# A change to a kernel

A Trainium2 kernel in raw Bass. Each change is traced through the code before it is run; then its result is given, and at the end why.

## The inputs

From the reference program:

~~~python
D_MODEL = 1024
BATCH = 1
SEQ = 256
DEPTH = 2
N_CONV_LAYERS = DEPTH // 2
N_MLA_LAYERS = DEPTH - N_CONV_LAYERS
CONV_WIDTH = 3
V_HEAD_DIM = 128
N_HEADS = D_MODEL // V_HEAD_DIM
QK_NOPE_DIM = 128
QK_ROPE_DIM = 64
KV_LORA_RANK = D_MODEL // 4
Q_LORA_RANK = 3 * D_MODEL // 8
D_FF = -(-8 * D_MODEL // (3 * 256)) * 256
ROPE_THETA = 10000.0
RMS_EPS = 1e-6
Q_BLOCK = 128
DEPTH_2 = 1
EPS = 1e-6
GRID_W = 64
D_MIX = D_MODEL
GLA_HEADS = 4
GLA_DK = 64
GLA_DV = 128
GLA_KEY_WIDTH = GLA_HEADS * GLA_DK
GLA_WIDTH = GLA_HEADS * GLA_DV
GLA_GATE_RANK = 16
GLA_GATE_NORM = 16.0
GLA_CHUNK = 64
ATT_HEADS = 8
ATT_KV_HEADS = 2
ATT_HEAD_DIM = 64
ATT_WIDTH = ATT_HEADS * ATT_HEAD_DIM
ATT_KV_WIDTH = ATT_KV_HEADS * ATT_HEAD_DIM
N_GROUPS = 8
EXPERTS_PER_GROUP = 8
N_EXPERTS = N_GROUPS * EXPERTS_PER_GROUP
TOP_K = 2
D_EXPERT = 512
MOE_BLOCK = 128
D_IN = 2336
_drawn_inputs = setup_inputs
def setup_inputs(seed=0):
    out = dict(first_inputs(seed))
    for name, value in second_inputs(seed + 1).items():
        if name != "x":
            out[name + "_2"] = value
    return out
def setup_inputs(seed=0):
    import zlib
    import numpy as np
    out = dict(_drawn_inputs(seed))
    spreads = {}
    factors = {'conv_ffn_norm_g': 3.571,
     'kv_norm_g': 6.471,
     'kv_latent_norm_g': 5.748,
     'mla_norm_g': 8.0,
     'mla_q_norm_g': 8.0,
     'mla_ffn_norm_g': 3.34,
     'gla_up_fwd_bias_2': 3.766,
     'gla_up_bwd_bias_2': 4.036,
     'gla_out_gain_2': 4.461,
     'q_norm_gain_2': 3.543,
     'k_norm_gain_2': 4.444,
     'att_out_gain_2': 4.831,
     'norm2_gain_2': 2.947,
     'b_group_2': 8.0,
     'b_expert_2': 7.219,
     'final_gain_2': 2.826}
    for name, (base, spread) in spreads.items():
        noise = np.random.default_rng([zlib.crc32(name.encode()), seed]).standard_normal(out[name].shape)
        drawn = base * np.exp(spread * noise) if base else spread * noise
        out[name] = __import__('jax').numpy.asarray(drawn.astype(out[name].dtype))
    for name, factor in factors.items():
        out[name] = (out[name] * factor).astype(out[name].dtype)
    return out
~~~

## The kernel

This version passes the check below. Parts that the changes do not touch are left out, as marked.

~~~python
import concourse.bass as bass
from concourse import mybir
import numpy as np
F32 = mybir.dt.float32
F32R = mybir.dt.float32r
I32 = mybir.dt.int32
U32 = mybir.dt.uint32
ALU = mybir.AluOpType
ACT = mybir.ActivationFunctionType
AX = mybir.AxisListType.X
P = 128
T = 256
TT = T // P
D = 1024
# ... lines 15 to 29 left out
NE = NG * EPG
DE = 512
CAP = 32
QUAD = P // CAP
BIG_NEG = -3.0e38
UNIT = 2048
# ... lines 36 to 73 left out
        at, n = CONST[name]
# ... lines 75 to 86 left out
    for tt in range(TT):
# ... lines 88 to 90 left out
        at = CONST["ax_cos"][0] + 32 * tt
        c[:, at:at + 32] = np.cos(ang)
        at = CONST["ax_sin"][0] + 32 * tt
# ... lines 94 to 98 left out
def program(nc, a, consts_d, out):
    sems, chained = {}, {}
    def s(name):
        name = chained.get(name, name)
        if name not in sems:
            sems[name] = nc.alloc_semaphore(name)
        return sems[name]
# ... lines 106 to 133 left out
    def mark(name, n):
        sem, base = stages.get(name, (name, 0))
        return s(sem), base + n
# ... lines 137 to 145 left out
    late_consts, frow = (nc.alloc_sbuf_tensor_at(name, [P, D], F32, offset=behind + 4 * D * q) for q, name in enumerate(("late_consts", "frow")))
# ... lines 147 to 167 left out
    at = nc.lookup_mloc(x_slots).addr
    xS_hi, xS_lo, xT_hi, xT_lo = (nc.alloc_sbuf_tensor_at(name, [P, KD, T], F32R, offset=at + 4 * UNIT * q)
                                  for q, name in enumerate(("xS_hi", "xS_lo", "xT_hi", "xT_lo")))
    WORK = 14336
    work = sb("work", [P, WORK])
    h = sb("h", [P, TT, D])
    small = sb("small", [P, 248])
# ... lines 175 to 180 left out
    ps = nc.alloc_psum_tensor("ps", [P, 8, 512], F32)
# ... lines 182 to 185 left out
        at, n = CONST[name]
# ... lines 187 to 190 left out
    def wk(at, n):
        assert at + n <= WORK
        return work[:, at:at + n]
    def bank(b, n=512, at=0):
        return ps[:, b, at:at + n]
    def num(u, i=None):
        return u if i is None else i * RAW + u
    def load(sp, u, unit, i=None):
# ... lines 199 to 208 left out
    def pair_hi(act, q):
        u = U_WOUT + q
        act.wait_ge(s(f"raw_full{u % RAW}"), 16 * (u // RAW + 1))
        act.activation(pair_part(q, 0)[0], pair_part(q, 1)[1], ACT.Copy).then_inc(s("hi_done"), 1)
# ... lines 213 to 216 left out
    def split_hi(act, u, n, i=None):
# ... lines 218 to 221 left out
        act.activation(w_split[:, u % SPLIT, 0, 0:n], raw[:, u % RAW, 0:n], ACT.Copy).then_inc(s("hi_done"), 1)
# ... lines 223 to 228 left out
        at = slice(n * half, n * half + n)
        dve.wait_ge(s("hi_done"), u + 1)
        return dve.tensor_tensor(w_split[:, u % SPLIT, 1, at], raw[:, u % RAW, at], w_split[:, u % SPLIT, 0, at].bitcast(F32), ALU.subtract)
    def first_hi(act):
        half = UNIT // 2
        act.wait_ge(s("first_half"), 16)
        act.activation(w_split[:, 0, 0, 0:half], raw[:, 0, 0:half], ACT.Copy).then_inc(s("first_hi"), 1)
        act.wait_ge(s("raw_full0"), 16)
        act.activation(w_split[:, 0, 0, half:UNIT], raw[:, 0, half:UNIT], ACT.Copy).then_inc(s("hi_done"), 1)
    def first_lo(dve):
        half = UNIT // 2
# ... lines 240 to 275 left out
    def by_token(pe, u, outs, x, chunks, k, c, n, first, last_unit, cols=None, i=None, between=None, ready=None, tiles=range(TT)):
        unit_ready(pe, u, i)
        hi, lo = weights(u, k, c)
        for tt in tiles:
# ... lines 280 to 297 left out
        for tt in range(TT):
# ... lines 299 to 342 left out
    SQ = (2048, 8448)
    def square(act, tag, q, tt):
# ... lines 345 to 348 left out
        act.activation(wk(SQ[tag == "n2"], D), x, ACT.Square, accum_out=small[:, tt:tt + 1]).then_inc(s("all_ssq"), 1)
    def norm_act(act, tag, after):
        for tt in range(TT):
# ... lines 352 to 355 left out
        pool.tensor_tensor(small[:, 4 + tt:5 + tt], small[:, 2 + tt:3 + tt], const("half")[:, 0:1], ALU.pow).then_inc(s("all_rstd"), 1)
    def norm_pool(pool, tag):
        for tt in range(TT):
# ... lines 359 to 366 left out
        for tt in range(TT):
# ... lines 368 to 370 left out
        for tt in range(TT):
# ... lines 372 to 376 left out
    def turn_rows(pe, prev, tag, tt, ks):
        pe.wait_ge(*mark(f"{prev}_h", 1 if tt == 0 else 2 + ks[0] // 4))
# ... lines 379 to 385 left out
        for ks in (range(4), range(4, KD)):
# ... lines 387 to 407 left out
    def both_rstd_pool(pool, tag, at=4):
        pool.wait_ge(*mark(f"{tag}_mean", 1))
        pool.tensor_tensor(small[:, at:at + 2], small[:, 2:4], const("half")[:, 0:1].broadcast_to([P, 2]), ALU.pow).then_inc(s("all_rstd"), 1)
# ... lines 411 to 413 left out
        for tt in range(TT):
# ... lines 415 to 418 left out
        for tt in range(TT):
# ... lines 420 to 426 left out
    def operand_act(act, tag, psum_tag, banks, gain, dst, first=0, at=0, also=None):
# ... lines 428 to 435 left out
    def operand_dve(dve, tag, banks, gain, dst, first=0):
# ... lines 437 to 445 left out
    FIRST_ROWS = [("conv_norm", "conv_norm_g"), ("conv_w", "conv_w")]
# ... lines 447 to 453 left out
    def parameter_columns(pe, part, b):
# ... lines 455 to 459 left out
        pe.transpose(bank(b, n), work[0:n, ROW_AT + P * part:ROW_AT + P * part + P], ident[0:n, 0:n]).then_inc(s("pcol_T"), 1)
# ... lines 461 to 463 left out
    CONV_ORDER = (1, 2, 0)
# ... lines 465 to 494 left out
        last = by_token(pe, u, ACC, (aT_hi[:, j % 2], aT_lo[:, j % 2]), [0, 1], 2, D, 512, False, j == JC - 1,
                        between=first_rows(pe, "cv", "ffn1") if j == JC - 1 else None)
        last.then_inc(s("used"), 1)
    def conv_act(act):
# ... lines 499 to 504 left out
        for j in range(JC):
# ... lines 506 to 515 left out
            act.activation(wk(CV, 512), bank(conv_bank(j, 0)), ACT.Copy).then_inc(s("cv_c"), 1)
# ... lines 517 to 586 left out
    def ffn_pe(pe, n, base):
        t = f"ffn{n}"
        prev, after = (("cv", "mla"), ("mla", "n1"))[n - 1]
# ... lines 590 to 598 left out
        def down(u, slot_j, jj, i=None, last_block=False):
            pe.wait_ge(s(f"{t}_alo"), jj)
            last = by_token(pe, u, ACC, (aT_hi[:, slot_j], aT_lo[:, slot_j]), [0, 1], 2, D, 512, False, last_block, i=i,
                            between=first_rows(pe, t, after) if last_block else None)
            last.then_inc(s("used"), 1)
# ... lines 604 to 680 left out
        for first, count, width in groups:
# ... lines 682 to 698 left out
    def rope_tables_dve(dve):
# ... lines 700 to 704 left out
        for tt in range(TT):
# ... lines 706 to 716 left out
        dve.tensor_scalar(ang, ang, -1.0, float(np.pi / 2), ALU.mult, ALU.add).then_inc(s("angles"), 1)
# ... lines 718 to 836 left out
        for tt in range(TT):
# ... lines 838 to 845 left out
        for half in range(2):
# ... lines 847 to 869 left out
    def mla_act(act):
# ... lines 871 to 876 left out
        def latent_squares(units, b, n, at):
# ... lines 878 to 881 left out
            last.then_inc(s("all_ssq"), 1)
# ... lines 883 to 891 left out
        def queries_read(done, first, heads, b):
            act.wait_ge(*done)
            act.activation(wk(QN + T * first, T * heads), ps[:, b:b + heads // 2, :].rearrange("p b n -> p (b n)"), ACT.Copy).then_inc(s("qn_read"), 1)
        def keys_read(q, b):
            act.wait_ge(s("keys"), q + 1)
            act.activation(wk(KN + 1024 * q, 1024), ps[:, b:b + 2, :].rearrange("p b n -> p (b n)"), ACT.Copy).then_inc(s("kn_read"), 1)
        def rotated_read(half):
            act.wait_ge(s("qpe_T"), half + 1)
            act.activation(wk(QPT + 512 * half, 512), bank(half), ACT.Copy).then_inc(s("qpt"), 1)
        def head(t):
# ... lines 902 to 910 left out
            if 1 <= t <= HEADS:
# ... lines 912 to 915 left out
                act.activation(wk(PT + 384 * (v % 2), 384), bank(2, 384), ACT.Copy).then_inc(s("pt_read"), 1)
            if t >= 2:
                v = t - 2
                act.wait_ge(s("att"), v + 1)
                act.activation(xT_hi[:, v, :], bank(3, T, T * (v % 2)), ACT.Copy).then_inc(s("at_hi"), 1)
# ... lines 921 to 924 left out
        act.activation(wk(KPT, T), bank(3, T), ACT.Copy).then_inc(s("kpt"), 1)
# ... lines 926 to 928 left out
        for half in range(2):
# ... lines 930 to 947 left out
    def mla_dve(dve):
# ... lines 949 to 957 left out
        for tt in range(TT):
# ... lines 959 to 966 left out
        for tt in range(TT):
# ... lines 968 to 972 left out
        for tt in range(TT):
# ... lines 974 to 977 left out
        def rotate(b):
# ... lines 979 to 981 left out
            dve.sem_inc(s("qpe"), 1)
# ... lines 983 to 1038 left out
    def end1_dve(dve):
# ... lines 1040 to 1044 left out
        for tt in range(TT):
            dve.tensor_tensor(h[:, tt, :], h[:, tt, :], wk(GROW, D), ALU.mult).then_inc(s("gained"), 1)
# ... lines 1047 to 1051 left out
        for tt in range(TT):
# ... lines 1053 to 1056 left out
    def end1_act(act):
# ... lines 1058 to 1061 left out
        for tt in range(TT):
            act.wait_ge(s("gained"), tt + 1)
            act.activation(wk(D * tt, D), h[:, tt, :], ACT.Square, accum_out=small[:, 6 + tt:7 + tt]).then_inc(s("all_ssq"), 1)
# ... lines 1065 to 1067 left out
        pool.tensor_tensor(small[:, 24:26], small[:, 22:24], const("half")[:, 0:1].broadcast_to([P, 2]), ALU.pow).then_inc(s("all_rstd"), 1)
# ... lines 1069 to 1117 left out
        for tt in range(TT):
# ... lines 1119 to 1122 left out
    def gla_scores_pe(pe):
        pe.wait_ge(*mark("qe_ke", 1))
        pe.wait_ge(*mark("sg_read", 1))
        for d in range(2):
            for n in range(NCH):
                for r in range(2):
                    for par in range(2):
                        rows = slice(64 * par, 64 * par + 64)
# ... lines 1131 to 1144 left out
    def gla_kv_pe(pe):
        pe.wait_ge(*mark("klt", 1))
        for odd in (1, 0):
            if not odd:
                pe.wait_ge(*mark("masked", 1))
            for d, n in ((d, n) for d in range(2) for n in range(NCH) if n % 2 == odd and n != (NCH - 1, 0)[d]):
                rows = slice(64 * (n % 2), 64 * (n % 2) + 64)
# ... lines 1152 to 1162 left out
        for tt in range(TT):
# ... lines 1164 to 1168 left out
    def gla_past_pe(pe):
        for n in range(NCH):
            half = slice(64 * (n % 2), 64 * (n % 2) + 64)
            for r in range(2):
                for par in range(2):
                    rows = slice(64 * par, 64 * par + 64)
# ... lines 1175 to 1183 left out
        for tt in range(TT):
# ... lines 1185 to 1191 left out
    def win_act(act):
# ... lines 1193 to 1197 left out
        for tt in range(TT):
            for r in range(2):
                dst = wk(QK + 640 * tt, 512).rearrange("p (i r c) -> p i r c", r=2, c=AD)[:, :, r, :]
                act.activation(dst, bank(4 + tt, 256, 256 * r).rearrange("p (i c) -> p i c", c=AD), ACT.Copy, scale=row_scale(tt))
            act.activation(wk(QK + 640 * tt + 512, P), bank(7, P, 256 * tt), ACT.Copy, scale=row_scale(tt))
            last = act.activation(wk(AV + P * tt, P), bank(7, P, 256 * tt + P), ACT.Copy, scale=row_scale(tt))
# ... lines 1204 to 1213 left out
        act_step(act, act.activation(blk(5), blk(3), ACT.Exp, scale=-1.0))
# ... lines 1215 to 1218 left out
        for tt in range(TT):
            last = act.activation(wk(SG + 512 * tt, 512), bank(6 + tt), ACT.Silu, scale=row_scale(tt))
# ... lines 1221 to 1223 left out
        act.activation(xw(QT, 1024), ps[:, 0:2, :].rearrange("p b n -> p (b n)"), ACT.Copy)
        act.wait_ge(*mark("akT", 1))
        act.activation(wk(KT, T), bank(2, T), ACT.Copy).then_inc(s("akt"), 1)
        act.wait_ge(*mark("d1d3", 1))
        act.activation(blk(4), blk(2), ACT.Exp).then_inc(s("e"), 1)
        act.activation(blk(6), blk(2), ACT.Exp, scale=-1.0).then_inc(s("e"), 1)
# ... lines 1230 to 1233 left out
        for tt in range(TT):
            last = act.activation(wk(GV + 512 * tt, 512), bank(4 + tt), ACT.Copy, scale=row_scale(tt))
# ... lines 1236 to 1238 left out
    def qk_squares_dve(dve):
        parts = [(A[5], 0, 1024), (A[6], 1024, 256)]
        dve.wait_ge(*mark("qk_read", 1))
        for at, first, n in parts:
            last = dve.tensor_tensor(wk(at, n), wk(QK + first, n), wk(QK + first, n), ALU.mult)
        last.then_inc(s("qk_squared"), 1)
        dve.wait_ge(s("qk_squared"), 1)
        for at, first, n in parts:
            last = dve.tensor_reduce(small[:, 88 + first // AD:88 + (first + n) // AD],
# ... lines 1248 to 1272 left out
        for tt in range(TT):
# ... lines 1274 to 1278 left out
        for tt in range(TT):
# ... lines 1280 to 1286 left out
    def win_dve(dve):
# ... lines 1288 to 1296 left out
        dve.tensor_tensor(work[0:16, ZT:ZT + 512].rearrange("p (z t) -> p z t", z=2), ps[0:16, 6, :].rearrange("p (z t) -> p z t", z=2),
# ... lines 1298 to 1305 left out
        dve.tensor_tensor(wk(GQ, 1024).rearrange("p (q t) -> p q t", q=4), ps[:, 2:4, :].rearrange("p b (q t) -> p (b q) t", q=2),
# ... lines 1307 to 1349 left out
    def gla_masked_dve(dve):
        dve.wait_ge(s("mask_room"), 1)
        dve.wait_ge(*mark("gscores", 1))
        for d in range(2):
            for half in range(2):
                rows = slice(64 * half, 64 * half + 64)
                at = CONST["keep_b" if d else "keep_f"][0]
                mask = cst[rows, at:at + 64].bitcast(U32)[:, None, :].broadcast_to([64, 4, 64])
                for par in range(2):
                    dst = work[rows, A[(3, 7)[d]]:A[(3, 7)[d]] + 1024].rearrange("p (g c) -> p g c", c=2 * P)[:, :, par * P + 64 * half:par * P + 64 * half + 64]
                    src = ps[rows, 6 + par, 256 * d:256 * d + 256].rearrange("p (g c) -> p g c", c=64)
                    last = dve.copy_predicated(dst, mask, src)
        last.then_inc(s("masked"), 1)
    def gla_states_dve(dve):
# ... lines 1364 to 1367 left out
        for q in range(3):
            for d in range(2):
                n = q + 1 if d == 0 else 2 - q
                m = n - 1 if d == 0 else n + 1
                for r in range(2):
# ... lines 1373 to 1375 left out
                    else:
                        prev = wk(A[(5, 8)[d]] + 256 * (m - 1 if d == 0 else m) + DV * r, DV)
                        at = A[2] + 512 * d + T * r + CH * m + LAST[d]
                        last = dve.scalar_tensor_tensor(dst, prev, work[:, at:at + 1], added(d, m, r), ALU.mult, ALU.add)
# ... lines 1380 to 1385 left out
        for tt in range(TT):
# ... lines 1387 to 1397 left out
    def gqa_pe(pe):
        def scores(t):
            c, par = slot(t)
            rows = slice(64 * par, 64 * par + 64)
            for tt in range(TT):
                last = pe.matmul(bank(t % 2, T, T * tt), xw(QT, 1024)[rows, T * c + P * tt:T * c + P * tt + P],
                                 work[rows, KT:KT + T], start=True, stop=True, skip_group_check=True)
# ... lines 1405 to 1412 left out
        def weighted(v):
# ... lines 1414 to 1416 left out
            for tt in range(TT):
                for kk in range(TT):
                    last = pe.matmul(bank(O_BANK, AD, T * tt + AD * (v % 4)), xw(PT2 + 512 * (v % 2) + T * kk + P * tt, P),
                                     wk(AV + P * kk + AD * (v // 4), AD), start=kk == 0, stop=kk == 1, skip_group_check=True)
# ... lines 1421 to 1424 left out
        def part_out(q, tt, part):
            unit_ready(pe, U_WOUT + q)
            hi, lo = weights(U_WOUT + q, 2, D)
            cs = slice(512 * part, 512 * part + 512)
            for i, ch in enumerate((2 * q, 2 * q + 1)):
                last = passes(pe, ACC[tt][part], oT[0][:, ch, tt * P:(tt + 1) * P], oT[1][:, ch, tt * P:(tt + 1) * P],
# ... lines 1431 to 1477 left out
        for tt in range(TT):
# ... lines 1479 to 1481 left out
    def gqa_act(act):
        for t in range(AH + 1):
            if t < AH:
# ... lines 1485 to 1488 left out
                for tt in range(TT):
                    last = act.activation(xw(PB2 + 512 * (t % 2) + T * tt, T), bank(t % 2, T, T * tt), ACT.Exp,
                                          bias=small[:, m + tt:m + tt + 1], scale=AD ** -0.5,
                                          accum_out=small[:, m + 2 + tt:m + 3 + tt])
                last.then_inc(s("aexps"), 1)
            if t == 4:
                act.wait_ge(*mark("past", 1))
                act.activation(blk(0), ps[:, 6:8, :].rearrange("p b n -> p (b n)"), ACT.Copy).then_inc(s("past_read"), 1)
            if t >= 1:
# ... lines 1498 to 1501 left out
                act.activation(xw(PT2 + 512 * (v % 2), 512), bank(P_BANK), ACT.Copy).then_inc(s("apt_read"), 1)
            if t >= 7:
                pair_hi(act, t - 6)
            if t == 1:
                act.wait_ge(*mark("kl_T", 1))
                act.activation(blk(6), ps[:, 4:6, :].rearrange("p b n -> p (b n)"), ACT.Copy).then_inc(s("klt"), 1)
            if t == 4:
                for tt in range(TT):
                    act.wait_ge(*mark("osum", tt + 1))
                    for q in range(4 * tt, 4 * tt + 4):
                        last = act.activation(wk(A[2] + P * q, P), wk(OSUM + P * q, P), ACT.Square, accum_out=small[:, 64 + q:65 + q])
                    last.then_inc(s("all_ssq"), 1)
# ... lines 1514 to 1516 left out
        for tt in range(TT):
            last = act.activation(wk(A[2] + 512 * tt, 512), xw(OA + 512 * tt, 512), ACT.Square, accum_out=small[:, 164 + tt:165 + tt])
        last.then_inc(s("all_ssq"), 1)
        operand_act(act, "mo", "on_T", [(ON_BANK, 2), (ON_BANK + 1, 2)], lambda k: col("att_out", k), oT, first=4)
    def gqa_dve(dve):
# ... lines 1522 to 1565 left out
        for tt in range(TT):
            last = dve.tensor_scalar(xw(ON + 512 * tt, 512), xw(OA + 512 * tt, 512), small[:, 168 + tt:169 + tt], None, ALU.mult)
        last.then_inc(s("on"), 1)
        operand_dve(dve, "mo", [(ON_BANK, 2), (ON_BANK + 1, 2)], lambda k: col("att_out", k), oT, first=4)
# ... lines 1570 to 1574 left out
    GU, SI, AT, YS, ST = 8448, 8704, 8832, 9088, 9600
    N2 = 0
    BLK = D // QUAD
    xstat = wk(XSTAT, 1024).rearrange("p (k m) -> p k m", m=P)
    astat = [wk(AT + 128 * b, 128).rearrange("p (c j m) -> p c j m", c=2, m=CAP) for b in range(2)]
    RANK_BANK, COUNT_BANK = (0, 2), 2
    N2_SUM, N2_MEAN = 4, 6
    def residual(pe, parts):
        for j in parts:
            for tt in range(TT):
                pe.matmul(bank(4 + j, BLK, BLK * tt), ident, h[:, tt, BLK * j:BLK * j + BLK], start=tt == 0, stop=True, skip_group_check=True)
    def first_gather(pe, tt):
        pe.wait_ge(s(("sel_first", "sel")[tt]), 1)
        for half, b in enumerate((3, 1)):
            for k in range(4 * half, 4 * half + 4):
                last = pe.matmul(bank(b, P, (k % 4) * P), h[:, tt, P * k:P * k + P], sel[:, tt, :],
                                 start=tt == k % 4 == 0, stop=tt == 1, skip_group_check=True)
            if tt:
                last.then_inc(s(("x_first", "x_second")[half]), 1)
    def router_pe(pe):
        def logits(tt):
            for k in range(KD):
# ... lines 1597 to 1600 left out
                last = pe.matmul(bank(4 + tt, NG + NE), wk(XT2 + T * k + P * tt, P), wr[:, k, :], start=k == 0, stop=k == KD - 1,
                                 skip_group_check=True)
# ... lines 1603 to 1612 left out
        pe.matmul(bank(RANK_BANK[0], NE), const("before"), a0, start=True, stop=True, skip_group_check=True).then_inc(s("ranks"), 1)
        pe.matmul(bank(RANK_BANK[1], NE), const("ones"), a0, start=True, stop=False, skip_group_check=True)
# ... lines 1615 to 1618 left out
        pe.matmul(bank(RANK_BANK[1], NE), const("before"), a1, start=False, stop=True, skip_group_check=True).then_inc(s("ranks"), 1)
        residual(pe, (0,))
    def x_half(act, quad):
        act.wait_ge(s("x_first"), quad + 1)
        for k in range(4):
            last = act.activation(xstat[:, k, :], bank(3, P, P * k), ACT.Copy, scale=col("norm2", k))
        last.then_inc(s("xa"), 1)
    def router_act(act):
        def squares(tt):
# ... lines 1628 to 1630 left out
            act.activation(wk(SQ[1], D), h[:, tt, :], ACT.Square, accum_out=tiny[:, N2_SUM + tt:N2_SUM + tt + 1]).then_inc(s("all_ssq"), 1)
        def turned(tt, b):
            act.wait_ge(*mark("n2_T", 4 * tt + b + 1))
            for q in range(2):
                last = act.activation(wk(XT2 + 512 * b + T * q + P * tt, P), bank(b, P, T * q + P * tt), ACT.Copy, scale=col("norm2", 2 * b + q))
# ... lines 1636 to 1644 left out
        for tt in range(TT):
            m = 40 * tt
            act.wait_ge(s("gmax"), tt + 1)
            act.activation(wk(TMP + 16 * tt, NG), wk(LG + 72 * tt, NG), ACT.Exp, bias=small[:, m + 8:m + 9],
                           accum_out=small[:, m + 9:m + 10]).then_inc(s("gsum"), 1)
        for tt in range(TT):
# ... lines 1651 to 1653 left out
    def router_dve(dve):
        def add_part(q):
# ... lines 1656 to 1660 left out
            src = ps[:, 4 + 2 * tt + at // 512:4 + 2 * tt + (at + n) // 512, :].rearrange("p b n -> p (b n)")
# ... lines 1662 to 1667 left out
        def mean(tt):
            dve.wait_ge(*mark("n2_ssq", tt + 1))
            dve.tensor_scalar(tiny[:, N2_MEAN + tt:N2_MEAN + tt + 1], tiny[:, N2_SUM + tt:N2_SUM + tt + 1], 1.0 / D, EPS, ALU.mult, ALU.add)\
                .then_inc(s("all_mean"), 1)
# ... lines 1672 to 1675 left out
        mean(0)
        add_part(2)
        turned(1, 1)
        mean(1)
# ... lines 1680 to 1710 left out
        def first_select(tt):
# ... lines 1712 to 1714 left out
            dve.tensor_tensor(sel[:, tt, :].rearrange("p (j m) -> p j m", j=QUAD), iota[:, None, 1:CAP + 1].broadcast_to([P, QUAD, CAP]),
                              wk(RANK + NE * tt, QUAD)[:, :, None].broadcast_to([P, QUAD, CAP]), ALU.is_equal)\
# ... lines 1717 to 1725 left out
    def by_tile(at, n=1):
        return small[:, 0:80].rearrange("p (t c) -> p t c", c=40)[:, :, at:at + n]
    def choices_dve(dve):
# ... lines 1729 to 1735 left out
        for tt in range(TT):
            last = dve.tensor_scalar(wk(GATE + NE * tt, NE), wk(ONE + 128 * tt, NE), by_tile(36)[:, tt, :], None, ALU.mult)
        dve_step(dve, last)
        for tt in range(TT):
# ... lines 1740 to 1744 left out
        more = T // CAP - 1
        for q in range(more):
            last = dve.tensor_scalar(small[:, 131 + q:132 + q], small[:, 130:131], float(CAP * (q + 1)), None, ALU.is_gt)
# ... lines 1748 to 1752 left out
    def round_count(eng):
        return eng.value_load(rounds_i[0:1, 0:1], min_val=1, max_val=T // CAP)
# ... lines 1755 to 1760 left out
    QUADS = NE // QUAD
# ... lines 1762 to 1767 left out
    RING_FROM, IN_RING = 3 * FIRST_STEP - 1, 6
    assert LOOPS * LOOP + FIRST_STEP == NE - 2 and LOOP == QUAD
# ... lines 1770 to 1778 left out
    def expert_loop(eng, r, step):
        with eng.Fori(0, LOOPS) as i:
            for q in range(FIRST_STEP, FIRST_STEP + LOOP):
                step(i * LOOP + q, r * NE + i * LOOP + q, r * QUADS + i * (LOOP // QUAD) + q // QUAD, q, True, (r, i))
    def one_step(step, r, e, more):
        i = LOOPS if e >= FIRST_STEP else 0
        step(e, r * NE + e, r * QUADS + e // QUAD, e - i * LOOP, more, (r, i))
    def slot_of(d):
# ... lines 1787 to 1792 left out
        if k in (2, 9):
            return wk(0 if k == 2 else OUT_AT, 2 * UNIT).rearrange("p (u n) -> p u n", u=2)
        if k in (3, 4):
            at = X_SLOT + (0 if k == 4 else 2 * UNIT)
            return x_slots[:, at:at + 2 * UNIT].rearrange("p (u n) -> p u n", u=2)
        at = RAW + 2 * ((U_WOUT + 1 + k - 6) % SPLIT)
        return ring[:, at:at + 2, :]
    APART_LOADS = 3
    def apart_chunk(k):
        at = (wk(XT2, D), wk(XT2 + D, D), frow[:, :], late_consts[:, :])[k]
# ... lines 1803 to 1814 left out
    def moe_sp(sp):
# ... lines 1816 to 1826 left out
        def whole(d, at):
            sp.dma_start(slot_of(d), a["moe_units"][bass.ds(at, 1)].rearrange("a p (u n) -> p (a u) n", u=2)).then_inc(landed(d), 16)
        def apart(r):
            def chunk(dst, k, n):
                sp.dma_start(dst, a["moe_units"][APART, :, D * k:D * (k + n)]).then_inc(landed(APART), 16)
# ... lines 1832 to 1839 left out
            chunk(frow[:, :], 2, 1)
        def refill(r, d):
            sp.wait_ge(s("moe_read"), r * DOUBLES + last_in(d) + 1)
            whole(d, d)
        def one_round(r):
            if not isinstance(r, int):
                sp.wait_ge(s("combined"), r + 1)
# ... lines 1847 to 1860 left out
            sp.wait_ge(s("moe_read"), r * DOUBLES + (APART + 1))
            sp.dma_start(frow[:, :], a["final_gain_2"][None, :].broadcast_to([P, D])).then_inc(s("rows_loaded"), 16)
            first = RING_FROM + IN_RING
            with sp.Fori(0, (DOUBLES - 1 - first) // IN_RING) as i:
                for k in range(IN_RING):
                    sp.wait_ge(s("moe_read"), r * DOUBLES + i * IN_RING + (last_in(first + k) + 1))
                    whole(first + k, i * IN_RING + (first + k))
            sp.wait_ge(s("moe_read"), r * DOUBLES + last_in(DOUBLES - 1) + 1)
            for half, sem in ((0, landed(DOUBLES - 1)), (1, s("moe_last"))):
                sp.dma_start(slot_of(DOUBLES - 1)[:, half, :], a["moe_units"][DOUBLES - 1, :, UNIT * half:UNIT * half + UNIT]).then_inc(sem, 16)
            if isinstance(r, int):
# ... lines 1872 to 1879 stand in the diff
        def up_like(at, d, b, lane, half):
            if d == APART:
                pe.wait_ge(landed(d), at[0] * (16 * APART_LOADS) + 16 * APART_LOADS)
                w = [apart_chunk(k) for k in range(4)]
            else:
                w = double(at, d).rearrange("p u (k s c) -> p (u k) s c", k=2, s=2)
                w = [w[:, k] for k in range(4)]
            for k in range(4):
                for j in range(QUAD):
                    last = pe.matmul(ps[CAP * j:CAP * j + CAP, b, 0:BLK], xstat[:, 4 * half + k, CAP * lane:CAP * lane + CAP],
# ... lines 1890 to 1904 stand in the diff
            for k in range(4 * half, 4 * half + 4):
                for tt in range(TT):
                    last = pe.matmul(bank(b, P, (k % 4) * P), h[:, tt, P * k:P * k + P], sel[:, tt, :],
                                     start=tt == 0, stop=tt == 1, skip_group_check=True)
            last.then_inc(s(("x_first", "x_second")[half]), 1)
        def turn(E, par, b):
            pe.wait_ge(s("gu_read"), E + 1)
            pe.wait_ge(s("tsel"), E + 1)
            for c in range(2):
                pe.transpose(bank(b, P, P * c), wk(GU + P * c, P), ident)
# ... lines 1915 to 1929 stand in the diff
                pe.wait_ge(s("xa"), quad + 1)
            up_like(at, d, par, lane, 0)
            pe.wait_ge(s("y_out"), E)
            turn(E - 1, 1 - par, T_BANK)
            if q >= 2:
                combine(par)
# ... lines 1936 to 1943 left out
            down(at, d + 2, T_BANK, 1 - par)
        def one_round(r):
            g, quad = r * NE, r * QUADS
            if isinstance(r, int):
                first_gather(pe, 1)
                for tt in range(TT):
                    last = pe.matmul(bank(COUNT_BANK, NE), const("ones"), wk(AA + NE * tt, NE), start=tt == 0, stop=tt == 1, skip_group_check=True)
# ... lines 1951 to 1971 left out
            up_like(at, d, 1, QUAD - 1, 0)
            pe.wait_ge(s("y_out"), g + (NE - 1))
            turn(g + (NE - 2), 0, T_BANK)
            combine(1)
            up_like(at, d + 1, 1, QUAD - 1, 1)
            pe.wait_ge(s("a_mul"), g + (NE - 1))
# ... lines 1978 to 1991 stand in the diff
        act.activation(tiny[:, 2:3], cst[:, 0:1], ACT.Silu)
        act.sem_inc(s("y_out"), 1)
        def gu_out(at, d, par):
            act.wait_ge(s("moe_read"), doubles_before(at, d + 2))
            act.activation(wk(GU, BLK), bank(par, BLK), ACT.Copy).then_inc(s("gu_read"), 1)
        def turned(E, par, b):
            act.wait_ge(s("gu_T"), E + 1)
            act.activation(wk(ST + 256 * par, 256), bank(b, 256, 256), ACT.Copy)
            act.activation(wk(SI, 128).rearrange("p (c j m) -> p c j m", c=2, j=2),
                           bank(b, 256).rearrange("p (c s j m) -> p c s j m", c=2, s=2, j=2)[:, :, 0, :, :], ACT.Silu).then_inc(s("si"), 1)
        def y_out(at, d, par, b):
            act.wait_ge(s("moe_read"), doubles_before(at, d + 1))
            act.activation(wk(YS + BLK * par, BLK), bank(b, BLK), ACT.Copy).then_inc(s("y_out"), 1)
        def step(e, E, quad, q, more, at):
            d, par, lane = 3 * q - 1, q % 2, q % QUAD
# ... lines 2007 to 2010 left out
            y_out(at, d + 2, 1 - par, T_BANK)
        def one_round(r):
# ... lines 2013 to 2021 left out
                act.wait_ge(s("rounds"), 1)
                n = round_count(act)
            one_step(step, r, NE - 2, False)
            at, q = (r, LOOPS), NE - 1 - LOOPS * LOOP
            d = 3 * q - 1
            turned(g + (NE - 2), 0, T_BANK)
# ... lines 2028 to 2042 stand in the diff
        gain2 = pcol[:, ROWS["norm2"] + 4:ROWS["norm2"] + 8]
        def column(at, e, tt, n=1):
            if isinstance(e, int):
                return wk(at + NE * tt + e, n)
            return work[:, bass.ds(e + (at + NE * tt), n)]
        def select(e, quad):
            for tt in range(TT):
                chosen = dve.tensor_tensor(sel[:, tt, :].rearrange("p (j m) -> p j m", j=QUAD),
                                           const("iota")[:, None, 1:CAP + 1].broadcast_to([P, QUAD, CAP]),
                                           column(RANK, e, tt, QUAD)[:, :, None].broadcast_to([P, QUAD, CAP]), ALU.is_equal)
# ... lines 2053 to 2057 left out
        def places(e, par):
            for tt in range(TT):
                last = dve.tensor_scalar(wk(TSEL + 256 * par + P * tt, P).rearrange("p (j m) -> p j m", j=QUAD),
                                         const("iota")[:, None, 1:CAP + 1].broadcast_to([P, QUAD, CAP]), column(RANK, e, tt), column(GATE, e, tt),
# ... lines 2062 to 2067 left out
        def a_mul(E, par, b):
            dve.wait_ge(s("si"), E + 1)
            dve.tensor_tensor(astat[par], bank(b, 256).rearrange("p (c s j m) -> p c s j m", c=2, s=2, j=2)[:, :, 1, :, :],
                              wk(SI, 128).rearrange("p (c j m) -> p c j m", c=2, j=2), ALU.mult).then_inc(s("a_mul"), 1)
        def step(e, E, quad, q, more, at):
            par, lane = q % 2, q % QUAD
# ... lines 2074 to 2079 left out
        def one_round(r):
# ... lines 2081 to 2092 left out
                dve.wait_ge(s("rounds"), 1)
                n = round_count(dve)
            one_step(step, r, NE - 2, False)
            a_mul(g + (NE - 2), 0, T_BANK)
            places(NE - 1, 1)
            a_mul(g + (NE - 1), 1, X_BANK)
            dve.tensor_scalar(wk(RANK, 2 * NE), wk(RANK, 2 * NE), -float(CAP), None, ALU.add).then_inc(s("next_ranks"), 1)
# ... lines 2100 to 2149 stand in the diff
                v = a[src]
                v = v.rearrange({1: "(k p) -> k p", 2: "a (k p) -> (a k) p", 3: "a b (k p) -> (a b k) p"}[len(v.shape)], p=P)
                first = names is FIRST_ROWS
                row = ROWS[name] - (0 if first else N_FIRST)
                at = ROW_AT + (0 if first else P)
                eng.dma_start(work[row:row + v.shape[0], at:at + P], v).then_inc(s("first_params" if first else "params"), 16)
        @block.sync
        def _(sp):
            for tt in range(TT):
                sp.dma_start(h[:, tt, :], a["x"][0, P * tt:P * tt + P, :]).then_inc(s(f"h_loaded{tt}"), 16)
            first, half = conv_unit(CONV_ORDER[0], 0)[0], UNIT // 2
            sp.dma_start(raw[:, 0, 0:half], first[:, 0:half]).then_inc(s("first_half"), 16)
            sp.dma_start(raw[:, 0, half:UNIT], first[:, half:UNIT]).then_inc(s("raw_full0"), 16)
# ... lines 2163 to 2170 left out
            for base, n, units, first in ((U_FFN1, 1, mla_units, U_MLA), (U_FFN2, 2, win_units, U_WIN)):
# ... lines 2172 to 2175 left out
                        j = i * 2 + (1 + q)
                        load(sp, base + 2 + 3 * q, ffn_unit(n, 0, j), i)
                        load(sp, base + 3 + 3 * q, ffn_unit(n, 1, j), i)
                        load(sp, base + 4 + 3 * q, ffn_unit(n, 2, i * 2 + q), i)
                load(sp, base + N_FFN - 1, ffn_unit(n, 2, JF - 1))
                for q, unit in enumerate(units):
                    load(sp, first + q, unit)
# ... lines 2183 to 2191 stand in the diff
            pool.memset(zeros[:, :].bitcast(F32), 0.0).then_inc(s("zeros"), 1)
            pool.wait_ge(s("ident_loaded"), 16)
            norm_pool(pool, "cv")
            pool.wait_ge(s("consts_loaded"), 16)
            load_rows(pool, OTHER_ROWS)
            with nc.allow_non_contiguous_dma(reason="256 words"):
                pool.dma_start(pos_i[:, :], a["positions"][0].rearrange("(t p) -> p t", p=P)).then_inc(s("params"), 16)
# ... lines 2199 to 2222 left out
                pool.tensor_tensor(tiny[:, N2 + tt:N2 + tt + 1], tiny[:, N2_MEAN + tt:N2_MEAN + tt + 1], const("half")[:, 0:1], ALU.pow)\
# ... lines 2224 to 2260 left out
def columns(w, starts, width):
    return np.stack([w[:, c:c + width].reshape(-1, P, width).transpose(1, 0, 2).reshape(P, -1) for c in starts])
def rows(w, starts, height):
    return np.stack([w[r:r + height].reshape(-1, P, w.shape[1]).transpose(1, 0, 2).reshape(P, -1) for r in starts])
def in_turn(*units):
    return np.stack(units, axis=1).reshape(-1, P, units[0].shape[2])
def packed_weights(v):
# ... lines 2268 to 2270 left out
    out["conv_units"] = in_turn(*(columns(w, [kind * D + c for c in every(D, 256)], 256) for kind in range(3)),
                                rows(v["conv_w_out"][0], every(D, 256), 256))
    for n, name in ((1, "conv_ffn"), (2, "mla_ffn")):
        w = v[name + "_w13"][0]
        out[f"ffn{n}_units"] = in_turn(*(columns(w, [kind * DFF + c for c in every(DFF, 256)], 256) for kind in range(2)),
                                       rows(v[name + "_w2"][0], every(DFF, 256), 256))
    out["dq_units"] = rows(v["mla_w_dq"][0], every(D, 512), 512)
    out["dkv_units"] = rows(v["w_dkv"], every(D, 512), 512)
    heads = v["mla_w_uq"][0].reshape(QR, HEADS, NOPE + ROPE)
    plain, turned = heads[:, :, 0:NOPE].reshape(QR, HEADS * NOPE), heads[:, :, NOPE:].reshape(QR, HEADS * ROPE)
# ... lines 2281 to 2284 left out
    out["wo_units"] = rows(v["mla_w_o"][0], every(D, 256), 256)
    w = v["w_in_2"][0]
    out["win_gate_units"] = columns(w, [1536], 160)
    halves_of = lambda at: rows(w[:, at:at + 512], every(D, 512), 512)
    out["win_units"] = np.concatenate([columns(w, [2080], 256), halves_of(1568), columns(w, [0, 256], 256), halves_of(1024), halves_of(512)])
    out["wout_units"] = rows(v["w_out_2"][0], every(D, 256), 256)
    up = np.stack([v[name][0].reshape(NE, 4, 2, P, DE).transpose(0, 1, 3, 2, 4) for name in ("w_gate_2", "w_up_2")], axis=4)
    up = up.reshape(NE, 2, 2, P, UNIT).transpose(0, 1, 3, 2, 4).reshape(NE, 2, P, 2 * UNIT)
    down = v["w_down_2"][0].reshape(NE, 4, P, D).transpose(0, 2, 1, 3).reshape(NE, P, 2 * UNIT)
# ... lines 2294 to 2300 stand in the diff
_INS = ["x", "positions", "conv_norm_g", "conv_w_in", "conv_w", "conv_w_out", "conv_ffn_norm_g", "conv_ffn_w13",
        "conv_ffn_w2", "kv_norm_g", "w_dkv", "kv_latent_norm_g", "w_ukv", "mla_norm_g", "mla_w_dq", "mla_q_norm_g",
        "mla_w_uq", "mla_w_o", "mla_ffn_norm_g", "mla_ffn_w13", "mla_ffn_w2", "final_norm_g", "norm1_gain_2",
        "w_in_2", "gla_up_fwd_2", "gla_up_fwd_bias_2", "gla_up_bwd_2", "gla_up_bwd_bias_2", "gla_out_gain_2",
        "q_norm_gain_2", "k_norm_gain_2", "att_out_gain_2", "w_out_2", "norm2_gain_2", "w_group_2", "b_group_2",
        "w_expert_2", "b_expert_2", "w_gate_2", "w_up_2", "w_down_2", "final_gain_2"]
def kernel(**inputs):
# ... lines 2308 to 2311 left out
    given = {name: np.asarray(inputs[name]) for name in _INS}
    units = packed_weights(given)
    for name, v in [(n, v) for n, v in given.items() if n not in PACKED] + list(units.items()):
        v = np.ascontiguousarray(v)
# ... lines 2316 to 2323 left out
~~~

## The check

Each version is built for the chip and then run in the instruction-level simulator with its race detector on. The run must end, and the outputs must be finite and agree with the reference within bounds. A version can fail by a data race, a semaphore race, a deadlock, NaN or inf, wrong values, a read of memory that it has not written, or a refusal by the build. The simulator fills memory that was never written with NaN and refuses most reads of bytes that still belong to an earlier tile.

## Change 1, to the kernel above

~~~diff
--- before.py
+++ after.py
@@ -1872,8 +1872,10 @@
                 sp.wait_ge(s("rounds"), 1)
                 return round_count(sp)
         rounds(sp, one_round)
+    HALF = D // 2
     def moe_pe(pe):
         pe.sem_inc(s("combined"), 1)
+        pe.sem_inc(s("half_combined"), 1)
         def double(at, d):
             pe.wait_ge(landed(d), turn_of(at, d) * 16)
             return slot_of(d)
@@ -1890,15 +1892,20 @@
                                      w[k][:, j // 2, BLK * (j % 2):BLK * (j % 2) + BLK], start=half == k == 0, stop=half == 1 and k == 3,
                                      skip_group_check=True)
             last.then_inc(s("moe_read"), 1)
-        def down_part(w, ks, b, par):
-            for k in ks:
+        def down(at, d, b, par):
+            w = double(at, d).rearrange("p u (k c) -> p (u k) c", k=2)
+            for k in range(4):
                 for j in range(QUAD):
                     last = pe.matmul(ps[CAP * j:CAP * j + CAP, b, 0:BLK], astat[par][:, k % 2, k // 2, :], w[:, k, BLK * j:BLK * j + BLK],
                                      start=k == 0, stop=k == 3, skip_group_check=True)
+            last.then_inc(s("moe_read"), 1)
+        def last_down(w, half):
+            for k in range(4):
+                for j in range(2):
+                    rows = slice(CAP * (2 * half + j), CAP * (2 * half + j) + CAP)
+                    last = pe.matmul(ps[rows, 0, 0:BLK], astat[1][:, k % 2, k // 2, :], w[:, half, HALF * k + BLK * j:HALF * k + BLK * j + BLK],
+                                     start=k == 0, stop=k == 3, skip_group_check=True)
             return last
-        def down(at, d, b, par):
-            w = double(at, d).rearrange("p u (k c) -> p (u k) c", k=2)
-            down_part(w, range(4), b, par).then_inc(s("moe_read"), 1)
         def gather(quad, half, b):
             if half == 0:
                 pe.wait_ge(s("sel"), quad + 1)
@@ -1915,15 +1922,14 @@
             for tt in range(TT):
                 last = pe.transpose(bank(b, P, 2 * P + P * tt), wk(TSEL + 256 * par + P * tt, P), ident)
             last.then_inc(s("gu_T"), 1)
-        def combine(par, final=False):
+        def combine(par, blocks=range(QUAD)):
             for tt in range(TT):
-                for j in range(QUAD):
+                for j in blocks:
                     rows = slice(CAP * j, CAP * j + CAP)
                     at = ST + 256 * par + P * tt
                     last = pe.matmul(bank(4 + j, BLK, BLK * tt), work[rows, at:at + P], work[rows, YS + BLK * par:YS + BLK * par + BLK],
                                      start=False, stop=True, skip_group_check=True)
-            if final:
-                last.then_inc(s("combined"), 1)
+            return last
         def step(e, E, quad, q, more, at):
             d, par, lane = 3 * q - 1, q % 2, q % QUAD
             if lane == 0:
@@ -1978,14 +1984,17 @@
             turn(g + (NE - 1), 1, X_BANK)
             down(at, d + 2, T_BANK, 0)
             pe.wait_ge(s("a_mul"), g + NE)
-            w = double(at, d + 3).rearrange("p u (k c) -> p (u k) c", k=2)
-            down_part(w, range(2), 0, 1)
+            w = double(at, d + 3)
+            last_down(w, 0).then_inc(s("half_down"), 1)
             pe.wait_ge(s("y_out"), g + NE)
-            combine(0)
+            combine(0, (0, 1))
+            pe.wait_ge(s("half_y"), r + 1)
+            combine(1, (0, 1)).then_inc(s("half_combined"), 1)
+            combine(0, (2, 3))
             pe.wait_ge(s("moe_last"), r * 16 + 16)
-            down_part(w, range(2, 4), 0, 1).then_inc(s("moe_read"), 1)
+            last_down(w, 1).then_inc(s("moe_read"), 1)
             pe.wait_ge(s("y_out"), g + (NE + 1))
-            combine(1, True)
+            combine(1, (2, 3)).then_inc(s("combined"), 1)
             return n
         rounds(pe, one_round)
     def moe_act(act):
@@ -2028,15 +2037,18 @@
             gu_out(at, d, 1)
             turned(g + (NE - 1), 1, X_BANK)
             y_out(at, d + 2, 0, T_BANK)
+            act.wait_ge(s("half_down"), r + 1)
+            act.activation(work[0:2 * CAP, YS + BLK:YS + 2 * BLK], ps[0:2 * CAP, 0, 0:BLK], ACT.Copy).then_inc(s("half_y"), 1)
             return n
         def last_out(done):
             act.wait_ge(s("moe_read"), done * DOUBLES)
-            act.activation(wk(YS + BLK, BLK), bank(0, BLK), ACT.Copy).then_inc(s("y_out"), 1)
+            act.activation(work[2 * CAP:P, YS + BLK:YS + 2 * BLK], ps[2 * CAP:P, 0, 0:BLK], ACT.Copy).then_inc(s("y_out"), 1)
         n = one_round(0)
         with act.If(n > 1):
             with act.Fori(1, n) as r:
                 last_out(r)
                 one_round(r)
+        end_squares(act, 0, n)
         last_out(n)
         return n
     def moe_dve(dve):
@@ -2100,50 +2112,44 @@
             dve.wait_ge(s("next_ranks"), r + 1)
             return n
         return rounds(dve, one_round)
-    HALF = D // 2
     def part_sums(tt, part):
         return ps[:, 4 + 2 * part:6 + 2 * part, BLK * tt:BLK * tt + BLK]
     def part_of(x, part):
         return x[:, HALF * part:HALF * part + HALF].rearrange("p (j n) -> p j n", j=2)
+    def end_squares(act, part, n):
+        act.wait_ge(s(("half_combined", "combined")[part]), n + 1)
+        for tt in range(TT):
+            act.activation(part_of(wk(SQ[0] + D * tt, D), part), part_sums(tt, part), ACT.Square, scale=1.0 / 32,
+                           accum_out=small[:, 2 * part + tt:2 * part + tt + 1]).then_inc(s("all_ssq"), 1)
     def end_act(act, n):
-        act.wait_ge(s("combined"), n + 1)
-        for tt in range(TT):
-            for part in range(2):
-                if (tt, part) != (0, 0):
-                    act.wait_ge(s("gained_out"), 1 if tt == 0 else 2)
-                act.activation(part_of(wk(SQ[0] + D * tt, D), part), part_sums(tt, part), ACT.Square, scale=1.0 / 32,
-                               accum_out=small[:, 2 * part + tt:2 * part + tt + 1]).then_inc(s("all_ssq"), 1)
-        act.wait_ge(*mark("end_rstd", TT))
-        act.activation(h[:, 1, HALF:D], h[:, 1, HALF:D], ACT.Copy, scale=small[:, 7:8]).then_inc(s("result_act"), 1)
-        act.wait_ge(s("result_act"), 1)
-        act.dma_start(out[0, P:T, HALF:D], h[:, 1, HALF:D]).then_inc(s("stored"), 16)
+        end_squares(act, 1, n)
+        act.wait_ge(s("gained_out"), 2)
+        for tt in range(TT):
+            act.wait_ge(*mark("end_rstd", tt + 1))
+            act.activation(h[:, tt, 0:HALF], h[:, tt, 0:HALF], ACT.Copy, scale=small[:, 6 + tt:7 + tt]).then_inc(s("result_act"), 1)
+        act.wait_ge(s("result_act"), 2)
+        act.dma_start(out[0, P:T, 0:HALF], h[:, 1, 0:HALF]).then_inc(s("stored"), 16)
     def end_pool(pool):
         for tt in range(TT):
             pool.wait_ge(*mark("end_mean", tt + 1))
             pool.tensor_tensor(small[:, 6 + tt:7 + tt], small[:, 4 + tt:5 + tt], const("half")[:, 0:1], ALU.pow).then_inc(s("all_rstd"), 1)
     def end_dve(dve, n):
-        def gained(part):
-            dve.tensor_tensor(part_of(h[:, 1, :], part), part_sums(1, part), part_of(frow[:, :], part), ALU.mult).then_inc(s("gained_out"), 1)
+        def gained(tt):
+            dve.tensor_tensor(part_of(h[:, tt, :], 0), part_sums(tt, 0), part_of(frow[:, :], 0), ALU.mult).then_inc(s("gained_out"), 1)
         def mean(tt):
-            dve.wait_ge(*mark("end_ssq", 2 * tt + 2))
+            dve.wait_ge(*mark("end_ssq", 3 + tt))
             dve.scalar_tensor_tensor(small[:, 4 + tt:5 + tt], small[:, tt:tt + 1], EPS, small[:, 2 + tt:3 + tt], ALU.add, ALU.add)                .then_inc(s("all_mean"), 1)
-        def first_rows_out(part):
-            return dve.scalar_tensor_tensor(part_of(h[:, 0, :], part), part_sums(0, part), small[:, 6:7], part_of(frow[:, :], part),
-                                            ALU.mult, ALU.mult)
         dve.wait_ge(s("rows_loaded"), n * 16)
-        dve.wait_ge(s("combined"), n + 1)
-        gained(1)
-        dve.wait_ge(*mark("end_ssq", 1))
-        gained(0)
-        mean(0)
-        dve.wait_ge(*mark("end_rstd", 1))
-        dve.wait_ge(*mark("end_ssq", 3))
-        first_rows_out(0)
-        mean(1)
-        first_rows_out(1).then_inc(s("result"), 1)
-        dve.wait_ge(s("gained_out"), 2)
-        dve.wait_ge(*mark("end_rstd", 2))
-        dve.tensor_scalar(h[:, 1, 0:HALF], h[:, 1, 0:HALF], small[:, 7:8], None, ALU.mult).then_inc(s("result"), 1)
+        dve.wait_ge(*mark("end_ssq", 2))
+        for tt in range(TT):
+            gained(tt)
+        for tt in range(TT):
+            mean(tt)
+        dve.wait_ge(*mark("end_ssq", 4))
+        for tt in range(TT):
+            dve.wait_ge(*mark("end_rstd", tt + 1))
+            dve.scalar_tensor_tensor(part_of(h[:, tt, :], 1), part_sums(tt, 1), small[:, 6 + tt:7 + tt], part_of(frow[:, :], 1),
+                                     ALU.mult, ALU.mult).then_inc(s("result"), 1)
     with nc.Block() as block:
         def load_rows(eng, names):
             for name, src in names:
@@ -2183,9 +2189,11 @@
             for q in range(2):
                 load_pair(sp, q, wout_units[q])
             moe_sp(sp)
-            for tt, width in ((0, D), (1, HALF)):
+            for tt, first in ((0, 0), (1, HALF)):
                 sp.wait_ge(s("result"), tt + 1)
-                sp.dma_start(out[0, P * tt:P * tt + P, 0:width], h[:, tt, 0:width]).then_inc(s("stored"), 16)
+                if tt == 0:
+                    sp.wait_ge(s("result_act"), 1)
+                sp.dma_start(out[0, P * tt:P * tt + P, first:D], h[:, tt, first:D]).then_inc(s("stored"), 16)
             sp.wait_ge(s("stored"), 48)
         @block.gpsimd
         def _(pool):
@@ -2294,7 +2302,8 @@
     stream = [up[0, 0], up[0, 1]]
     for e in range(1, NE):
         stream += [up[e, 0], up[e, 1], down[e - 1]]
-    out["moe_units"] = np.stack(stream + [down[NE - 1]])
+    last = v["w_down_2"][0, NE - 1].reshape(4, P, 2, D // 2).transpose(1, 2, 0, 3).reshape(P, 2 * UNIT)
+    out["moe_units"] = np.stack(stream + [last])
     return out
 PACKED = ["conv_w_in", "conv_w_out", "conv_ffn_w13", "conv_ffn_w2", "mla_ffn_w13", "mla_ffn_w2", "mla_w_dq", "w_dkv", "mla_w_uq",
           "w_ukv", "mla_w_o", "w_in_2", "w_out_2", "w_gate_2", "w_up_2", "w_down_2"]
~~~

### Trace

1. The hunks, in order.
 - `HALF` moves up. `moe_pe` gets an initial `sem_inc` of `half_combined`.
 - `down_part` goes. `down` inlines it. `last_down(w, half)` writes bank 0, rows 64·half to 64·half+63.
 - `combine` takes `blocks` and returns `last`. Banks 4 to 7, `ST`, `YS`.
 - PE tail: `half_down`, `half_y`, `half_combined`, then `moe_last`, `moe_read`, `combined`.
 - `moe_act`: `half_y` copy of rows 0:64, `last_out` copy of rows 64:128, `end_squares(act, 0, n)` before `last_out(n)`.
 - End stage: squares by part, ACT scales part 0 of `h`, DVE makes part 1. `small` columns 0 to 7, `gained_out`, `end_ssq`, `end_rstd`, `result`, `result_act`.
 - SP stores: full tile 0, right half of tile 1.
 - Host packing of the last double.

2. Names. `moe_act` calls `end_squares`, defined further down in the same scope. Engine bodies run inside the later `nc.Block()`, so the name is bound by then. `HALF` is bound before `last_down` is called.

3. Packing. `reshape(4, P, 2, D // 2).transpose(1, 2, 0, 3)` gives [p, half, k, c], 2·4·512 = 4096 words. The slot is [P, 2, 2048], and `w[:, half, HALF * k + BLK * j ...]` picks row 128k+p and column 512·half + 256j. For k=3, j=1 the end is 1536+256+256 = 2048, in bounds. The output block is 2·half+j at partition 32(2·half+j), the same block/partition pairing as `down` uses. `astat[1][:, k % 2, k // 2, :]` is unchanged. Values agree. Each half of the double now carries all four k, so the first half completes rows 0:64 alone, which the old k split could not.

4. Accumulation in bank 0. Half 0 starts in quadrants 0 and 1, half 1 in quadrants 2 and 3. The Trainium skill's page "PSUM — Partial Sum Buffer" says `first_mm` clears bits for the bank over the quadrants written only. Would half 1 disturb half 0? No, and half 0 has been read by then: PE waits `half_y` before `last_down(w, 1)`. ACT's read of bank 0 therefore cannot meet PE's next write there either.

5. Semaphore counts over rounds. Round r=0: `half_down` becomes 1, ACT waits `r + 1` = 1, `half_y` becomes 1, PE waits 1. Round 1 needs 2 and gets 2. `half_combined` is 1 initially and n+1 after n rounds; ACT waits n+1. `moe_read` still gets one increment for the last double, by `last_down(w, 1)`, so `done * DOUBLES` stands. `y_out` still gets one increment for the last expert, by `last_out`, and PE waits `g + (NE + 1)`. No wait can be met by a stranger's increment, since each new name has one incrementing engine.

6. Deadlock at the tail? ACT: `y_out` for NE-2, wait `half_down`, copy, `half_y`, then for the final round wait `half_combined`. PE: `half_down`, wait `y_out` g+NE (issued by ACT before its wait on `half_down`), `half_y`, `half_combined`, `moe_last`, `moe_read`. Nothing PE needs before `half_combined` lies behind ACT's `end_squares`. In a non-final round ACT goes to `last_out(r)`, waiting `moe_read`, also available. No cycle.

7. `YS + BLK` rows. ACT writes rows 0:64 after `half_down`. PE's earlier readers (`combine(1)` for expert NE-3) precede that matmul, and the page "TensorE: Matmul & The Clock Gate" says matmuls complete in program order. `combine(1, (0, 1))` reads rows 0:64 after `half_y`; `last_out` writes rows 64:128, read only after `y_out` g+NE+1. Disjoint and ordered. The partition starts 0 and 64 match between PSUM source and SBUF destination.

8. Banks 4 to 7. `combine(·, (0, 1))` touches banks 4 and 5 for both tt; `(2, 3)` touches 6 and 7. After `half_combined`, ACT squares part 0 from `ps[:, 4:6]` while PE writes banks 6, 7 and 0. No shared bank. All use `start=False`, and block j writes only bank 4+j, where `combine(0, ...)` still comes before `combine(1, ...)`, so the order of blocks changes no sum. DVE reads banks 4 and 5 after `end_ssq` 2, when both ACT squares of them are complete; ACT then reads banks 0, 6, 7. DVE reads 6 and 7 after `end_ssq` 4, past ACT's last read and, through `combined`, past PE. No collision.

9. SBUF written early by `end_squares(act, 0, n)`: `SQ[0] = 2048`, so words 2048:2560 and 3072:3584 of `work`. The old code wrote them after `combined`. Who still uses `work` then? PE reads `ST` at 9600 up, `YS` at 9088 up, `astat` at 8832 up, and the second half of `slot_of(DOUBLES - 1)`. `slot_of` has `wk(0 if k == 2 else OUT_AT, 2 * UNIT)`: for k = 2 its half 1 is words 2048:4096. Is the last double in slot k = 2? If so, the `moe_last` load and `last_down(w, 1)` would be unordered with the squares.

10. The lines mapping d to k are left out. With `IN_RING` = 6, the slot of the last double equals that of `RING_FROM`: (DOUBLES-1-RING_FROM) is a multiple of 6 for 192 doubles, 186 for `FIRST_STEP` = 2 or 174 for 6. Which k that is cannot be had from printed lines. The other slots, `x_slots`, `ring` and possibly `OUT_AT`, do not include words 2048:4096 as far as printed. If slot 2 holds any earlier double, its read precedes `half_down` on PE and closes. This stays the open risk.

11. `small` columns 0 and 1 are now written before `combined`. DVE's remaining printed work at that point is the `RANK` update, in `work`, which was not ordered with `combined` before either. `h` is read by PE in gathers and residuals, all before `half_down`; DVE's `gained` waits for `end_ssq` 2, which follows.

12. End stage counts. `end_ssq`: 1 and 2 are part 0 for tt 0 and 1, 3 and 4 part 1. `mean(0)` waits 3 and reads columns 0 and 2, both present. `mean(1)` waits 4, columns 1 and 3. There are four increments as before, so bases of the chained semaphore hold. EPS enters once; the scale 1/32 squared is 1/1024. Pool gives columns 6 and 7. DVE waits `end_rstd` tt+1 before use, as does ACT. `frow` is read after `rows_loaded` n·16.

13. Outputs. Part 0 is sum·gain, then scaled by ACT; part 1 is sum·rstd·gain. ACT waits `gained_out` 2 before reading `h` part 0. SP stores tile 0 after `result` 1 and `result_act` 1, covering both halves. Tile 1: SP right half after `result` 2, ACT left half after `result_act` 2. `stored` totals 16·3 = 48. Every word is stored once. Each DVE instruction has one PSUM tensor input, which is legal.

14. Weighing. Counts, layout, banks and stores close. The riskiest new access is the early write of words 2048:3584 by `end_squares(act, 0, n)`. It would race only if the final double sits at `wk(0, ...)`, one slot among several, and the printed lines do not place it there. For the other buffers `half_combined` after `half_y` closes the order. The forecast is a pass, with a data race as the remaining possibility.

Verdict before the run: it passes the check (chance of passing: 73 in 100).

### Result

The version passed the check. It also gave the right result on a Trainium2 chip.

## Why change 1 passed

A near version failed with a data race:

~~~text
PsumBankConflict: PSUM bank conflict (core 0): Activation READ(ps) and the earlier DVE READ(ps) both use PSUM bank 4, partitions 0-31, and nothing orders them: the earlier instruction is DVE instruction #902 and engine Activation is only synchronized with DVE instructions through #899.
Prior Instruction I-3184 : DVE TensorTensor out=[dt.float32@h_set:[[2048, 128], [1, 512]]] in=[dt.float32@ps_set+2048:[[4096, 128], [512, 2], [1, 256]], dt.float32@frow_50_set:[[1024, 128], [1, 512]]] op=AluOpType.mult  update:S[gained_out]++1
[cut]
~~~

From that version to this one (the hunks that bear on the fault; 2 others are left out):

~~~diff
--- before.py
+++ after.py
@@ -2137,23 +2135,20 @@
             pool.tensor_tensor(small[:, 6 + tt:7 + tt], small[:, 4 + tt:5 + tt], const("half")[:, 0:1], ALU.pow).then_inc(s("all_rstd"), 1)
     def end_dve(dve, n):
-        def gained(tt, part):
-            dve.tensor_tensor(part_of(h[:, tt, :], part), part_sums(tt, part), part_of(frow[:, :], part), ALU.mult).then_inc(s("gained_out"), 1)
+        def gained(tt):
+            dve.tensor_tensor(part_of(h[:, tt, :], 0), part_sums(tt, 0), part_of(frow[:, :], 0), ALU.mult).then_inc(s("gained_out"), 1)
         def mean(tt):
             dve.wait_ge(*mark("end_ssq", 3 + tt))
             dve.scalar_tensor_tensor(small[:, 4 + tt:5 + tt], small[:, tt:tt + 1], EPS, small[:, 2 + tt:3 + tt], ALU.add, ALU.add)                .then_inc(s("all_mean"), 1)
         dve.wait_ge(s("rows_loaded"), n * 16)
-        dve.wait_ge(s("half_combined"), n + 1)
-        gained(1, 0)
-        gained(0, 0)
-        dve.wait_ge(s("combined"), n + 1)
-        gained(1, 1)
-        mean(0)
-        mean(1)
-        dve.wait_ge(*mark("end_rstd", 1))
-        dve.scalar_tensor_tensor(part_of(h[:, 0, :], 1), part_sums(0, 1), small[:, 6:7], part_of(frow[:, :], 1), ALU.mult, ALU.mult)\
-            .then_inc(s("result"), 1)
-        dve.wait_ge(s("gained_out"), 1)
-        dve.wait_ge(*mark("end_rstd", 2))
-        dve.tensor_scalar(h[:, 1, 0:HALF], h[:, 1, 0:HALF], small[:, 7:8], None, ALU.mult).then_inc(s("result"), 1)
+        dve.wait_ge(*mark("end_ssq", 2))
+        for tt in range(TT):
+            gained(tt)
+        for tt in range(TT):
+            mean(tt)
+        dve.wait_ge(*mark("end_ssq", 4))
+        for tt in range(TT):
+            dve.wait_ge(*mark("end_rstd", tt + 1))
+            dve.scalar_tensor_tensor(part_of(h[:, tt, :], 1), part_sums(tt, 1), small[:, 6 + tt:7 + tt], part_of(frow[:, :], 1),
+                                     ALU.mult, ALU.mult).then_inc(s("result"), 1)
     with nc.Block() as block:
         def load_rows(eng, names):
~~~

The easiest place to break was PSUM banks 4 and 5 at the tail. `end_squares(act, 0, n)` squares them on Activation as soon as `half_combined` arrives, and DVE's `gained` must read the same banks.

The near version let DVE in on that same signal: `dve.wait_ge(s("half_combined"), n + 1)`, then `gained(1, 0)` and `gained(0, 0)`. Both engines were released together with no edge between them. The message names `out` at `h` offset 0 and `ps_set+2048`, two blocks of 256 in banks 4 and 5. That is `gained(0, 0)`, DVE #902, against an Activation read of bank 4. The message does not say which; likely a part 0 square.

This version replaces that wait with `dve.wait_ge(*mark("end_ssq", 2))`, reached only when both part 0 squares are complete. `dve.wait_ge(*mark("end_ssq", 4))` does the same for banks 6 and 7 before the part 1 results. PE is kept apart by writing only banks 6, 7 and 0 after `half_combined`.

The deciding rule is in the message, and the Trainium skill's "PSUM — Partial Sum Buffer" agrees: two engines in one bank and quadrant collide, reads against reads included. The near version on a chip: not run; by that page it could return wrong data.

The trace in hindsight. The forecast was right. Step 8 decided it: DVE reads banks 4 and 5 only after `end_ssq` 2, and 6 and 7 only after `end_ssq` 4. Steps 9 and 10 rested on left-out lines, since the map from double to slot is not printed. The pass with the race detector on settles that doubt for the simulator: no unordered access was found between the early squares at words 2048:2560 and 3072:3584 and the last double's load or matmul. The recount of 192 doubles, and of 186 or 174 as multiples of 6, holds.

To carry over. When a reduction tail is split so that work starts on part of the PSUM banks early, check that every pair of engines reading one bank is ordered by the first reader's completion, since a shared producer signal releases both at once.
